# Transformer encoder layer with three gated mixing branches and SiLU feed-forward

A Trainium2 kernel in raw Bass, and a series of changes to it. Each change is traced through the code, then its result is given.

The Sync engine streams 300 weight pieces from HBM through the four slots of `raw`. Activation rounds each piece into `weight_hi`, Vector subtracts to form `weight_lo`, and the tensor engine sums the three products high·high, high·low and low·high in PSUM. Pieces fill numbered groups that alternate between `pair[0]` and `pair[1]`. Activation or Vector takes each finished group and raises `pair_free`, and the tensor engine starts group g only after group g − 2 has been taken. Pool does elementwise side work, and hand-written semaphores order the engines, and most dependent instructions of one engine too.

## The inputs

The reference program's inputs, by name, type and shape:

~~~text
x: float32 [1, 256, 2048]
mem: float32 [1, 256, 2048]
positions: int32 [1, 256]
ln_emb_g: float32 [2048]
ln_emb_b: float32 [2048]
hgrn_lb_logits: float32 [2, 2, 1024]
w_in: float32 [1, 2048, 13376]
hgrn_norm_g: float32 [1, 128]
mla_g_cq: float32 [1, 512]
mla_g_ckv: float32 [1, 512]
mla_w_uq: float32 [1, 512, 1536]
mla_w_ukv: float32 [1, 512, 2048]
mem_w_kv: float32 [1, 2048, 2048]
w_branch: float32 [1, 3, 1024, 2048]
w_o: float32 [1, 2048, 2048]
ln1_g: float32 [1, 2048]
ln1_b: float32 [1, 2048]
w_ffn_gate: float32 [1, 2048, 5632]
w_ffn_up: float32 [1, 2048, 5632]
w_ffn_down: float32 [1, 5632, 2048]
ln2_g: float32 [1, 2048]
ln2_b: float32 [1, 2048]
~~~

## The kernel

This version passes the check below. Parts that the changes do not touch are left out, as marked.

~~~python
from contextlib import ExitStack
import numpy as np
import concourse.bass as bass
from concourse import mybir
F32 = mybir.dt.float32
F32R = mybir.dt.float32r
I32 = mybir.dt.int32
ALU = mybir.AluOpType
ACT = mybir.ActivationFunctionType
P = 128
D = 2048
T = 256
TT = T // P
KD = D // P
BW = 1024
NB = BW // P
RANK = 512
KR = RANK // P
HEADS = 8
NOPE, ROPE, VD = 128, 64, 128
HALF = ROPE // 2
MEM_HEADS, MEM_HD = 4, 256
DFF = 5632
KF = DFF // P
PIECE = 2048
ALPHA = 2.0 ** 0.25
LN_EPS, RMS_EPS = 1e-5, 1e-6
MLA_SCALE = float(NOPE + ROPE) ** -0.5
MEM_SCALE = float(MEM_HD) ** -0.5
ROPE_THETA = 10000.0
LEVELS = 8
PI_A, PI_B = 6.28125, 0.0019350051879882812
PI_C = 2 * np.pi - PI_A - PI_B
ROUND = 12582912.0
PHASES = [("mem_k", 8), ("mem_v", 8), ("c_q", 4), ("c_kv", 4), ("f_fw", 8), ("f_bw", 8), ("q_hg", 8), ("i_hg", 8),
          ("uq_nope", 2), ("uq_rope", 1), ("uk", 2), ("uv", 2), ("k_rope", 1), ("q_mem", 8), ("g_hg", 8),
          ("gates", 48), ("branch", 24), ("w_o", 16), ("ffn", 88), ("down", 44)]
FIRST = {}
PIECES = 0
for _name, _count in PHASES:
    FIRST[_name] = PIECES
    PIECES += _count
GROUPS = {"mem_k": 4, "mem_v": 2, "q_mem": 4, "g_hg": 4, "f_fw": 4, "f_bw": 4, "q_hg": 4, "i_hg": 2, "c_q": 2, "c_kv": 2,
          "uq_nope": 4, "uq_rope": 2, "uk": 4, "uv": 2, "k_rope": 1, "gates": 12, "branch": 12, "w_o": 4, "ffn": 22,
          "down": 4}
GROUP = {}
_g = 0
for _name, _count in PHASES:
    GROUP[_name] = _g
    _g += GROUPS[_name]
TWO_BY_256 = ("gates", "branch", "ffn")
U_KM, U_VM, U_QM, U_G, U_GATES = 0, 4, 8, 12, 16
LOOK = 2
UNITS = U_GATES + 24
STATS_SLOT, NORM_SLOT = 6, 8
CONST_SLOT = 16
LN_SLOT = 11
HG_SLOT, HG_STEPS, PAIRS = FIRST["i_hg"] + 1, 13, 4
HG_END = HG_SLOT + HG_STEPS * PAIRS + 3
ATTN_SLOTS = [FIRST["q_mem"] + 4 + 4 * u for u in range(HEADS)] + [HG_END + 10 + 3 * u for u in range(MEM_HEADS)]
assert ATTN_SLOTS[-1] + 4 < FIRST["branch"]
UNITS_ATTN = len(ATTN_SLOTS)
class Nth:
    def __init__(self, c, i=None, step=0):
        self.c, self.i, self.step = c, i, step
    def __add__(self, k):
        return Nth(self.c + k, self.i, self.step)
    def at(self, m):
        assert self.step % m == 0
        return self.c % m
    def over(self, m):
        assert self.step % m == 0
        return self.c // m if self.i is None else self.i * (self.step // m) + self.c // m
    def value(self):
        return self.over(1)
def hg_count(pair, step):
    return 11 * pair + (step if step < 10 else 10)
def encoder_program(nc, stream, mem_t, x, pos, ln_rows, lb_logits, hg_gain, c_gains, inv_freq, identity, level_masks,
                    head_mask, out):
    scratch = nc.dram_tensor("scratch", (UNITS, P, 512), F32, kind="Internal").ap()
    h_scratch = nc.dram_tensor("h_scratch", (T, D), F32, kind="Internal").ap()
    KB = 1024
    base = -(-nc.sbuf_base // 128) * 128
    def at(name, kb, shape, dt=F32):
        return nc.alloc_sbuf_tensor_at(name, [P] + shape, dt, offset=base + int(kb * KB))
# ... lines 86 to 151 left out
    def cols(a, b):
        return small[:, a:b]
# ... lines 154 to 168 left out
    with ExitStack() as ctx:
        pair = [ctx.enter_context(nc.psum_tensor(f"pair{i}", [P, 2, 512], F32)) for i in range(2)]
        side = [ctx.enter_context(nc.psum_tensor(f"side{i}", [P, 512], F32)) for i in range(4)]
        def sem(name):
            return ctx.enter_context(nc.semaphore(name))
# ... lines 174 to 248 left out
        out_rows = sem("out_rows")
        merge_part = sem("merge_part")
        out_done = sem("out_done")
        block = ctx.enter_context(nc.Block())
        def turn_bank(b, k0):
            if k0 and b >= 6:
                return side[b - 6][:]
            if k0 and b >= 4:
                return pair[(GROUP["w_o"] + 3) % 2][:, b - 4, :]
            return side[b % 4][:]
        def unit_at(n, later):
            return ATTN_SLOTS.index(n - later) if n - later in ATTN_SLOTS else None
        def wait_taken(eng, g):
            g = g if isinstance(g, Nth) else Nth(g)
            eng.wait_ge(pair_free[g.at(2)], g.over(2) + 1)
        def hg_at(n, later):
            k = n - later - HG_SLOT
            return divmod(k, HG_STEPS) if 0 <= k < HG_STEPS * PAIRS else None
        @block.sync
        def _(sp):
            def phase(name, pattern, **sizes):
                return stream[FIRST[name]:FIRST[name] + dict(PHASES)[name]].rearrange(pattern, **sizes)
            def columns_of_two(n):
                half = 4 * 256
                for name in TWO_BY_256:
                    j = n.c - FIRST[name]
                    if 0 <= j < dict(PHASES)[name]:
                        if name == "gates":
                            c, b, q = j // 12, j // 4 % 3, j % 4
                            src = phase(name, "(c h b f) p e -> c b f p h e", h=2, b=3, f=2)[c, b, q // 2]
                        elif name == "branch":
                            c, b, q = j // 6, j // 2 % 3, j % 2
                            src = phase(name, "(c h b) p e -> c b p h e", h=2, b=3)[c, b]
                        else:
                            c, m, q = j // 8, j // 4 % 2, j % 4
                            src = phase(name, "(c h m f) p e -> m f c p h e", h=2, m=2, f=2)[m, q // 2]
                            src = src[c] if n.i is None else src[bass.ds(n.i, 1)].rearrange("o p h e -> p (o h) e")
                        return src[:, :, q % 2 * half:(q % 2 + 1) * half]
            def load(n):
                if n.c >= 4:
                    sp.wait_ge(piece_used, (n + -3).value())
                part = columns_of_two(n)
                if part is None:
                    src, dst = stream[n.c] if n.i is None else stream[bass.ds(n.value(), 1)]\
                        .rearrange("o p c -> p (o c)"), raw[:, n.at(4), :]
                else:
                    src, dst = part, raw[:, n.at(4), :].rearrange("p (h c) -> p h c", h=2)
                sp.dma_start(dst, src).then_inc(raw_full[n.at(4)], 16)
            def loads(a, b):
                rounds = (b - a) // 4
                if rounds > 1 and b <= FIRST["gates"]:
                    with sp.Fori(0, rounds) as i:
                        for j in range(4):
                            load(Nth(a + j, i, 4))
                    a += 4 * rounds
                for n in range(a, b):
                    load(Nth(n))
            def gain_and_bias(dst, row, r, done):
                sp.dma_start(dst[:, r, :], ln_rows[row + r:row + r + 1, :].to_broadcast([P, D])).then_inc(done, 16)
            for c in range(8):
                two = slice(2 * c, 2 * c + 2)
                sp.dma_start(mem_raw[:, two, :], mem_t[:, two, :]).then_inc(mem_in[c], 16)
                if c == 0:
                    load(Nth(0))
                if c == 3:
                    load(Nth(1))
            loads(2, 5)
            for t in range(TT):
                sp.dma_start(h_tok[:, t, :], x[t * P:(t + 1) * P, :]).then_inc(x_in[t], 16)
                load(Nth(5 + t))
            load(Nth(7))
            for r in range(2):
                gain_and_bias(ln0_rows, 0, r, rows_in)
# ... lines 322 to 343 left out
            for k, (unit, dst) in enumerate(((U_QM, q_mem[:].rearrange("p (u b) t -> p u (b t)", b=2)),
                                             (U_KM, k_mem[:].rearrange("p (u b) t -> p u (b t)", b=2)),
                                             (U_VM, v_mem[:].rearrange("p j t c -> p (j t) c")))):
                sp.dma_start(dst, scratch[unit:unit + 4].rearrange("u p c -> p u c")).then_inc(mem_back, 16)
                load(Nth(HG_END + 10 + k))
            first = FIRST["branch"]
            loads(HG_END + 13, first)
            for k in range(12):
# ... lines 352 to 358 left out
                if k >= 3:
                    wait_taken(sp, GROUP["branch"] + k - 3)
                unit = U_GATES + 2 * k
                sp.dma_start(gate[:, k % 3], scratch[unit:unit + 2].rearrange("u p c -> p u c"))\
                    .then_inc(gate_full[k % 3], 16)
            first = FIRST["w_o"]
            loads(first, first + 4)
            sp.wait_ge(merged_l, 8)
            sp.wait_ge(h_saved, 32)
            for c in range(4):
                part = slice(c * 512, (c + 1) * 512)
                sp.dma_start(z[:, :, part], h_scratch.rearrange("(t p) d -> p t d", p=P)[:, :, part])\
                    .then_inc(z_in[c], 16)
                load(Nth(first + 4 + c))
            for r in range(2):
                gain_and_bias(ln1_rows, 2, r, rows1_in)
                load(Nth(first + 8 + r))
            loads(first + 10, FIRST["ffn"])
            with sp.Fori(0, 11) as i:
                for j in range(8):
                    load(Nth(FIRST["ffn"] + j, i, 8))
            loads(FIRST["down"], FIRST["down"] + 4)
            sp.wait_ge(piece_used, FIRST["down"])
            for r in range(2):
                gain_and_bias(ln2_rows, 4, r, rows2_in)
                load(Nth(FIRST["down"] + 4 + r))
            loads(FIRST["down"] + 6, PIECES)
            for t in range(TT):
                for c in range(4):
                    part = slice(c * 512, (c + 1) * 512)
                    sp.wait_ge(out_rows, 4 * t + c + 1)
                    sp.dma_start(out[t * P:(t + 1) * P, part], z[:, t, part]).then_inc(out_done, 16)
            sp.wait_ge(out_done, 16 * 4 * TT)
        @block.gpsimd
        def _(pool):
            pool.memset(ones[:], 1.0).then_inc(ones_set, 1)
            def hg_pack_k(p, s):
                k = hg_count(p, s)
                dst = k_hat[:, k % 2]
                if s in (10, 12):
                    return
                if k >= 2:
                    pool.wait_ge(hg_mult, k - 1)
                if s == 11:
                    pool.wait_ge(hg_taken, hg_count(p, 9) + 1)
                    o = q_hg[:, 2 * p:2 * p + 2, :]
                    pool.tensor_tensor(dst, o, o, ALU.mult).then_inc(hg_packed_k, 1)
                    return
                if s == 9:
                    return
                pool.wait_ge(hg_made, 8 * p + max(s, 1))
                if s == 0:
                    pool.tensor_tensor(dst, pre_c[:], pre_d[:], ALU.add).then_inc(hg_packed_k, 1)
                    return
                w = 1 << (s - 1)
                for hand, src in ((0, pre_c), (1, pre_d)):
                    last = pool.tensor_copy(
                        dst.rearrange("p h (b e c) -> p (h b) e c", e=2, c=w)[:, :, hand, :],
                        src[:].rearrange("p h (b e c) -> p (h b) e c", e=2, c=w)[:, :, hand, :])
                last.then_inc(hg_packed_k, 1)
            for j in range(2):
                for g in range(2):
                    wait_taken(pool, GROUP["c_q"] + 2 * j + g)
                if j:
                    pool.wait_ge(c_summed, j)
                c = c_raw[:, KR * j:KR * (j + 1), :]
                pool.tensor_tensor(c_sq[:], c, c, ALU.mult).then_inc(c_squared, 1)
            for n in range(HG_SLOT, HG_END + 1):
                now = hg_at(n, 0)
                if now:
                    hg_pack_k(*now)
        @block.scalar
        def _(act):
            steps = [0]
            def chain(ins):
                steps[0] += 1
                ins.then_inc(act_step, 1)
                act.wait_ge(act_step, steps[0])
            def split_hi(n):
                act.wait_ge(raw_full[n.at(4)], (Nth(n.c // 4, n.i, n.step // 4).value() + 1) * 16)
                act.activation(weight_hi[:, n.at(4), :], raw[:, n.at(4), :], ACT.Copy).then_inc(h_ready, 1)
            def ended(n):
                act.wait_ge(piece_used, n.value() if isinstance(n, Nth) else n)
            def spill_group(n, g, unit, token_major=False):
                ended(n)
                for j in range(2 if token_major else 1):
# ... lines 445 to 459 left out
                    act.dma_start(scratch[w], spill[:, w % 4, :]).then_inc(spilled[w % 4], 16)
            def take(n, g, dst, func, columns=T):
                ended(n)
                act.activation(dst, pair[g % 2][:, :, 0:columns], func).then_inc(pair_free[g % 2], 1)
            for c in range(8):
                two = slice(2 * c, 2 * c + 2)
                act.wait_ge(mem_in[c], 16)
                act.activation(mem_hi[:, two, :], mem_raw[:, two, :], ACT.Copy).then_inc(mem_h, 1)
                if c in (0, 3):
                    split_hi(Nth(c // 3))
            split_hi(Nth(2))
            def swap_halves(blocks):
                for h in range(2):
                    for r in range(2):
                        to, of = 2 * HALF * h + HALF * r, 2 * HALF * h + HALF * (1 - r)
                        act.dma_start(rope_swapped[to:to + HALF, 0:blocks, :], rope_x[of:of + HALF, 0:blocks, :])\
                            .then_inc(swapped, 16)
            def root(k):
                act.wait_ge(var_ready, k + 1)
                r = rstd[:, k % 2:k % 2 + 1]
                act.activation(r, r, ACT.Sqrt).then_inc(root_ready, 1)
            def turned_part(b, k0):
                act.wait_ge(turned, k0 + b + 1)
                t, k = b // 4, 4 * (b % 4)
                act.activation(act_hi[:, k:k + 4, t * P:(t + 1) * P],
                               turn_bank(b, k0).rearrange("p (k t) -> p k t", k=4), ACT.Copy).then_inc(turned_h, 1)
            def load_table(func):
                act.activation(spare, hgain, func)
            def slot(n):
# ... lines 489 to 552 left out
                if n == FIRST["k_rope"] + 1:
                    act.wait_ge(q_rotated, 1)
                    ended(n)
                    g = GROUP["k_rope"]
                    act.activation(rope_x[:, 0, :], pair[g % 2][:, 0, 0:T], ACT.Copy).then_inc(pair_free[g % 2], 1)
                    wait_taken(act, g)
                    swap_halves(1)
# ... lines 560 to 579 left out
                if n == HG_END + 2:
                    act.wait_ge(g_back, 16)
                    act.activation(g_hg[:], g_hg[:], ACT.Sigmoid).then_inc(g_open, 1)
                if n == HG_END + 4:
                    act.wait_ge(hg_gated, 1)
                    act.activation(yh_hi[:], q_hg[:], ACT.Copy).then_inc(yh_h, 1)
                attention(n)
            def attention(n):
# ... lines 588 to 619 left out
            def turned_merged(c):
                for t in range(TT):
                    act.wait_ge(m_turned, 2 * c + t + 1)
                    act.activation(act_hi[:, 4 * c:4 * c + 4, t * P:(t + 1) * P],
                                   side[(2 * c + t) % 4][:].rearrange("p (k t) -> p k t", k=4), ACT.Copy)\
                       .then_inc(merged_h, 1)
# ... lines 626 to 650 left out
            def turned_ff(c):
                for t in range(TT):
                    act.wait_ge(ff_turned, c * 2 + (t + 1))
                    act.activation(ff_hi[:, bass.ds(c * 4, 4), t * P:(t + 1) * P],
                                   side[t][:].rearrange("p (k t) -> p k t", k=4), ACT.Copy).then_inc(ff_h, 1)
            def ffn_columns(i, first):
                def nth(k):
                    return Nth(k) if first else Nth(k, i, 8)
                n, g = FIRST["ffn"], GROUP["ffn"]
                load_table(ACT.Silu)
                for j in range(8):
# ... lines 662 to 664 left out
                    if j == 3:
                        ended(nth(n + 4))
                        wait_taken(act, Nth(g - 1) if first else Nth(g - 1, i, 2))
                        act.activation(silu[:], pair[g % 2][:], ACT.Silu).then_inc(pair_free[g % 2], 1)
            ffn_columns(0, True)
            with act.Fori(1, 11) as i:
# ... lines 671 to 680 left out
        def _(dve):
            steps = [0]
            def chain(ins):
                steps[0] += 1
                ins.then_inc(dve_step, 1)
                dve.wait_ge(dve_step, steps[0])
            def split_lo(n):
                dve.wait_ge(h_ready, (n + 1).value())
                dve.tensor_tensor(weight_lo[:, n.at(4), :], raw[:, n.at(4), :], weight_hi[:, n.at(4), :].bitcast(F32),
                                  ALU.subtract).then_inc(l_ready, 1)
# ... lines 691 to 697 left out
            split_lo(Nth(2))
            def part_stats(t, c, src):
                return dve.bn_stats(stats[:, t, c, :], src[:, t, c * 512:(c + 1) * 512])
            def row_stats(k, last):
                t = k % 2
                chain(last)
                chain(dve.bn_aggr(mv[:, t, :], stats[:, t, :, :].rearrange("p c k -> p (c k)")))
                dve.tensor_scalar(rstd[:, t:t + 1], mv[:, t, 1:2], LN_EPS, None, ALU.add).then_inc(var_ready, 1)
            def invert_root(k):
                dve.wait_ge(root_ready, k + 1)
                r = rstd[:, k % 2:k % 2 + 1]
                chain(dve.reciprocal(r, r))
            def norm_part(t, c, src, rows, done):
                part = slice(c * 512, (c + 1) * 512)
                v = src[:, t, part]
                chain(dve.scalar_tensor_tensor(out=v, in0=v, scalar=mv[:, t, 0:1], in1=rows[:, 0, part],
                                               op0=ALU.subtract, op1=ALU.mult))
                dve.scalar_tensor_tensor(out=v, in0=v, scalar=rstd[:, t:t + 1], in1=rows[:, 1, part], op0=ALU.mult,
                                         op1=ALU.add).then_inc(done, 1)
            def lo_of_turned(b, k0):
                t, k = b // 4, 4 * (b % 4)
                dve.wait_ge(turned_h, k0 + b + 1)
                dve.tensor_tensor(act_lo[:, k:k + 4, t * P:(t + 1) * P],
                                  turn_bank(b, k0).rearrange("p (k t) -> p k t", k=4),
                                  act_hi[:, k:k + 4, t * P:(t + 1) * P].bitcast(F32), ALU.subtract)\
                   .then_inc(turned_l, 1)
            def lower_bounds(first):
                if first:
                    dve.wait_ge(const_in, 16 * 7)
# ... lines 727 to 736 left out
            def angles():
# ... lines 738 to 747 left out
                dve.tensor_scalar(turns, turns, -1.0, float(np.pi / 2), ALU.mult, ALU.add).then_inc(angle, 1)
            def rotate(dst, blocks, k):
                dve.wait_ge(swapped, 64 * (k + 1))
                c, s = (a[:].rearrange("p (o t) -> p o t", o=1).to_broadcast([P, blocks, T]) for a in (cos, sin))
                x, other = rope_x[:, 0:blocks, :], rope_swapped[:, 0:blocks, :]
                dve.tensor_tensor(x, x, c, ALU.mult)
                dve.tensor_tensor(other, other, s, ALU.mult).then_inc(rope_turned, 1)
                dve.wait_ge(rope_turned, k + 1)
                return dve.scalar_tensor_tensor(out=dst, in0=other, scalar=rope_sign, in1=x, op0=ALU.mult, op1=ALU.add)
            def hg_make(p, s):
# ... lines 758 to 764 left out
                if s == 0:
                    if p == 0:
                        for g in (2, 3):
                            wait_taken(dve, GROUP["q_hg"] + g)
                        dve.wait_ge(f_done, 8)
                    dve.tensor_scalar(pre_c[:], f_fw[:, hs, :], -1.0, 1.0, ALU.mult, ALU.add)
                    dve.tensor_scalar(pre_d[:], f_bw[:, hs, :], -1.0, 1.0, ALU.mult, ALU.add)
                    dve.tensor_tensor(pre_a[:], q_hg[:, hs, :], f_fw[:, hs, :], ALU.mult)
                    dve.tensor_tensor(pre_b[:], q_hg[:, hs, :], f_bw[:, hs, :], ALU.mult).then_inc(hg_made, 1)
                    return
                if s == 1:
# ... lines 776 to 779 left out
                def totals(tot, f):
                    if s == 2:
                        return f[:, hs, :].rearrange("p h (b e) -> p (h b) e", e=2)
                    at_ = 2 * T - 4 * T // w
                    flat = tot[:].rearrange("p h t -> p (h t)")
                    return flat[:, at_:at_ + 2 * T // w].rearrange("p (b e) -> p b e", e=2)
                def blocks(a, hand):
                    return a[:].rearrange("p h (b e c) -> p (h b) e c", e=2, c=w)[:, :, hand, :]
# ... lines 788 to 821 left out
            def hg_norm(p):
                dve.wait_ge(hg_root, p + 1)
                chain(dve.reciprocal(hg_rs[:], hg_rs[:]))
                o = q_hg[:, 2 * p:2 * p + 2, :]
                dve.scalar_tensor_tensor(out=o, in0=o, scalar=hgain, in1=hg_rs[:], op0=ALU.mult, op1=ALU.mult)\
                   .then_inc(hg_normed, 1)
# ... lines 828 to 843 left out
            def attention_lo(n):
                u = unit_at(n, 4)
                if u is not None:
                    dve.wait_ge(y_h, u + 1)
                    if u < HEADS:
                        dve.tensor_tensor(ym_lo[:, u, :], side[3][:, 0:T], ym_hi[:, u, :].bitcast(F32), ALU.subtract)\
                           .then_inc(y_l, 1)
                    else:
                        b = 2 * (u - HEADS)
                        dve.tensor_tensor(yc_lo[:, b:b + 2, :], side[3][:].rearrange("p (k t) -> p k t", k=2),
                                          yc_hi[:, b:b + 2, :].bitcast(F32), ALU.subtract).then_inc(y_l, 1)
            def slot(n):
# ... lines 856 to 924 left out
                if n == HG_END + 3:
                    dve.wait_ge(g_open, 1)
                    dve.wait_ge(hg_normed, 4)
                    dve.tensor_tensor(q_hg[:], q_hg[:], g_hg[:], ALU.mult).then_inc(hg_gated, 1)
                if n == HG_END + 5:
                    dve.wait_ge(yh_h, 1)
                    dve.tensor_tensor(yh_lo[:], q_hg[:], yh_hi[:].bitcast(F32), ALU.subtract).then_inc(yh_l, 1)
                attention_lo(n)
            for n in range(1, FIRST["branch"]):
                slot(n)
            n = FIRST["branch"]
            split_lo(Nth(n + LOOK))
            g0 = GROUP["branch"]
            def lo_of_merged(c):
                for t in range(TT):
                    dve.wait_ge(merged_h, 2 * c + t + 1)
                    hi = act_hi[:, 4 * c:4 * c + 4, t * P:(t + 1) * P]
                    dve.tensor_tensor(act_lo[:, 4 * c:4 * c + 4, t * P:(t + 1) * P],
                                      side[(2 * c + t) % 4][:].rearrange("p (k t) -> p k t", k=4), hi.bitcast(F32),
                                      ALU.subtract).then_inc(merged_l, 1)
            for k in range(12):
                c, b = divmod(k, 3)
                split_lo(Nth(n + 1 + LOOK + 2 * k))
                if c and b == 0:
                    lo_of_merged(c - 1)
                acc, group = merged[:, c % 2], g0 + k
                dve.wait_ge(piece_used, n + 2 * k + 2)
                dve.wait_ge(gates_open, k + 1)
                if b == 2:
                    dve.wait_ge(merge_part, c + 1)
                dst = acc if b == 0 else product[:]
                dve.tensor_tensor(dst, pair[group % 2][:], gate[:, k % 3], ALU.mult).then_inc(pair_free[group % 2], 1)
                wait_taken(dve, group)
                if b:
                    dve.tensor_tensor(acc, acc, product[:], ALU.add).then_inc(merge_part if b == 1 else merged_sum, 1)
                split_lo(Nth(n + 2 + LOOK + 2 * k))
            n = FIRST["w_o"]
            g0 = GROUP["w_o"]
            def residual(g, c):
                zc = z[:, :, c * 512:(c + 1) * 512]
                dve.scalar_tensor_tensor(out=zc, in0=zc, scalar=ALPHA, in1=pair[g % 2][:], op0=ALU.mult, op1=ALU.add)\
                   .then_inc(pair_free[g % 2], 1)
                wait_taken(dve, g)
                for t in range(TT):
                    last = part_stats(t, c, z)
                return last
            def last_residual(g, k):
                t = k % 2
                zc = z[:, t, 3 * 512:4 * 512]
                ins = dve.scalar_tensor_tensor(out=zc, in0=zc, scalar=ALPHA, in1=pair[g % 2][:, t, :], op0=ALU.mult,
                                               op1=ALU.add)
                if t == 0:
                    chain(ins)
                else:
                    ins.then_inc(pair_free[g % 2], 1)
                    wait_taken(dve, g)
                row_stats(k, part_stats(t, 3, z))
# ... lines 982 to 1011 left out
            def lo_of_ff(c):
                for t in range(TT):
                    dve.wait_ge(ff_h, c * 2 + (t + 1))
                    dst = bass.ds(c * 4, 4)
                    dve.tensor_tensor(ff_lo[:, dst, t * P:(t + 1) * P],
                                      side[t][:].rearrange("p (k t) -> p k t", k=4),
                                      ff_hi[:, dst, t * P:(t + 1) * P].bitcast(F32), ALU.subtract).then_inc(ff_l, 1)
            def ffn_columns(i, first):
                def nth(k):
                    return Nth(k) if first else Nth(k, i, 8)
                n, g = FIRST["ffn"], GROUP["ffn"]
                for j in range(8):
                    split_lo(nth(n + 1 + LOOK + j))
                    if j == 0 and not first:
                        lo_of_ff(i - 1)
                dve.wait_ge(piece_used, nth(n + 8).value())
                wait_taken(dve, Nth(g) if first else Nth(g, i, 2))
                dve.tensor_tensor(ff[:], pair[(g + 1) % 2][:], silu[:], ALU.mult).then_inc(pair_free[(g + 1) % 2], 1)
            ffn_columns(0, True)
            with dve.Fori(1, 11) as i:
# ... lines 1032 to 1053 left out
        def _(pe):
            def begin(n):
                pe.wait_ge(l_ready, n.value() + 1)
            def begin_group(g):
                g = g if isinstance(g, Nth) else Nth(g)
                if g.c >= 2:
                    wait_taken(pe, g + -2)
            def features(n, out, width, column, kts, k0, hi, lo, first, last, parts=None):
                w_hi = weight_hi[:, n.at(4), :].rearrange("p (k c) -> p k c", c=width)
                w_lo = weight_lo[:, n.at(4), :].rearrange("p (k c) -> p k c", c=width)
                for k in range(kts):
                    f = slice(column, column + P)
                    a = k0 + k
                    if parts and k % 2 == 0:
                        pe.wait_ge(parts, a // 2 + 1)
                    pe.matmul(out, w_hi[:, k, f], hi[:, a, :], start=first and k == 0, stop=False)
                    pe.matmul(out, w_hi[:, k, f], lo[:, a, :], start=False, stop=False)
                    mm = pe.matmul(out, w_lo[:, k, f], hi[:, a, :], start=False, stop=last and k == kts - 1)
                return mm
            def tokens(n, g, k0, hi, lo, first, last, tiles=(0, 1)):
                two = any(0 <= n.c - FIRST[name] < dict(PHASES)[name] for name in TWO_BY_256)
                columns = "p (h k c) -> p k h c" if two else "p (k h c) -> p k h c"
                w_hi = weight_hi[:, n.at(4), :].rearrange(columns, h=2, c=256)
                w_lo = weight_lo[:, n.at(4), :].rearrange(columns, h=2, c=256)
                begin(n)
                for t in tiles:
                    out = pair[g % 2][:, t, :].rearrange("p (h c) -> p h c", h=2)
                    for k in range(4):
                        tok = slice(t * P, (t + 1) * P)
                        pe.matmul(out, hi[:, k0 + k, tok], w_hi[:, k, :], start=first and k == 0, stop=False)
                        pe.matmul(out, hi[:, k0 + k, tok], w_lo[:, k, :], start=False, stop=False)
                        mm = pe.matmul(out, lo[:, k0 + k, tok], w_hi[:, k, :], start=False, stop=last and k == 3)
                return mm
            def f_piece(n, g, half, hi, lo, halves=2, parts=None, between=None):
                begin(n)
                if half == 0:
                    begin_group(g)
                for b in range(2):
                    mm = features(n, pair[g.at(2)][:, b, 0:T], 256, b * P, 8, 8 * half, hi, lo, half == 0,
                                  half == halves - 1, parts if b == 0 else None)
                    if b == 0 and between:
                        between()
                mm.then_inc(piece_used, 1)
            def t_piece(n, g, quarter, quarters, hi, lo, between=None):
                if quarter == 0:
                    begin_group(g)
                g = g.at(2) if isinstance(g, Nth) else g
                first, last = quarter == 0, quarter == quarters - 1
                if between:
                    tokens(n, g, 4 * quarter, hi, lo, first, last, (0,))
# ... lines 1104 to 1119 left out
            def four_blocks(n, g, hi, lo, k0):
                begin(n)
                for b in range(4):
                    if b % 2 == 0:
                        begin_group(g + b // 2)
                    mm = features(n, pair[(g + b // 2) % 2][:, b % 2, 0:T], 512, b * P, 4, k0, hi, lo, True, True)
                mm.then_inc(piece_used, 1)
            def turn(b, src, k0, rows):
                t, k = b // 4, 4 * (b % 4)
                if b == 0 and not k0:
# ... lines 1130 to 1168 left out
            def attention(n):
# ... lines 1170 to 1195 left out
                if u is not None:
# ... lines 1197 to 1212 left out
                    mm.then_inc(scored, 1)
            def after(n):
                if LN_SLOT <= n < LN_SLOT + 4:
                    for b in (2 * (n - LN_SLOT), 2 * (n - LN_SLOT) + 1):
                        turn(b, h_tok, 0, h_done)
                for j in range(2):
                    if n == FIRST["c_q"] + 4 + 4 * j:
                        pe.wait_ge(ones_set, 1)
                        pe.wait_ge(c_squared, j + 1)
                        if j:
                            pe.wait_ge(c_var, j)
                        for b in range(KR):
                            mm = pe.matmul(side[2][:, 0:T], ones[:], c_sq[:, b, :], start=b == 0, stop=b == KR - 1)
                        mm.then_inc(c_summed, 1)
                now = hg_at(n, 1)
                if now:
                    hg_multiply(*now)
                attention(n)
            def f_phase(name, count, hi, lo):
                for j in range(count):
                    n = FIRST[name] + j
                    parts = mem_l if name == "mem_k" and j < 2 else None
                    f_piece(Nth(n), Nth(GROUP[name] + j // 2), j % 2, hi, lo, parts=parts)
                    after(n)
            def t_phase(name, count, quarters, hi, lo):
                for j in range(count):
                    n = FIRST[name] + j
                    t_piece(Nth(n), GROUP[name] + j // quarters, j % quarters, quarters, hi, lo)
                    after(n)
            f_phase("mem_k", 8, mem_hi, mem_lo)
            t_phase("mem_v", 8, 4, mem_hi, mem_lo)
            pe.wait_ge(turned_l, 8)
            f_phase("c_q", 4, act_hi, act_lo)
            f_phase("c_kv", 4, act_hi, act_lo)
            f_piece(Nth(FIRST["f_fw"]), Nth(GROUP["f_fw"]), 0, act_hi, act_lo)
            after(FIRST["f_fw"])
            f_piece(Nth(FIRST["f_fw"] + 1), Nth(GROUP["f_fw"]), 1, act_hi, act_lo)
            f_piece(Nth(FIRST["f_fw"] + 2), Nth(GROUP["f_fw"] + 1), 0, act_hi, act_lo)
            f_piece(Nth(FIRST["f_fw"] + 3), Nth(GROUP["f_fw"] + 1), 1, act_hi, act_lo)
            with pe.Fori(0, 5) as i:
                for j in range(4):
                    f_piece(Nth(FIRST["f_fw"] + 4 + j, i, 4), Nth(GROUP["f_fw"] + 2 + j // 2, i, 2), j % 2, act_hi,
                            act_lo)
            t_phase("i_hg", 8, 4, act_hi, act_lo)
            for name, c in (("uq_nope", 0), ("uq_rope", 0), ("uk", 1)):
                pe.wait_ge(c_lo_done, c + 1)
                for j in range(GROUPS[name] // 2):
                    n = FIRST[name] + j
                    four_blocks(Nth(n), GROUP[name] + 2 * j, c_hi, c_lo, KR * c)
                    after(n)
            for j in range(2):
                n = FIRST["uv"] + j
                begin_group(GROUP["uv"] + j)
                tokens(Nth(n), GROUP["uv"] + j, KR, c_hi, c_lo, True, True).then_inc(piece_used, 1)
                after(n)
            begin_group(GROUP["k_rope"])
            n = Nth(FIRST["k_rope"])
            begin(n)
            features(n, pair[GROUP["k_rope"] % 2][:, 0, 0:T], P, 0, KD, 0, act_hi, act_lo, True, True)\
                .then_inc(piece_used, 1)
# ... lines 1273 to 1277 left out
            pe.wait_ge(y_l, UNITS_ATTN)
            def turn_tokens(src, bank):
                for j in range(4):
                    mm = pe.transpose(bank[:, j * P:(j + 1) * P], src[:, j * P:(j + 1) * P], ident[:])
                return mm
            def turn_merged(c):
                pe.wait_ge(merged_sum, c + 1)
                for t in range(TT):
                    if c >= 2:
                        pe.wait_ge(merged_l, 2 * c + t - 3)
                    turn_tokens(merged[:, c % 2, t, :], side[(2 * c + t) % 4]).then_inc(m_turned, 1)
# ... lines 1289 to 1301 left out
            def turn_first_tile(q):
                if q >= 2:
                    for b in (2 * q - 4, 2 * q - 3):
                        turn(b, z, 8, h_done)
            begin_group(GROUP["w_o"] + 3)
            tile_by_tile(FIRST["w_o"] + 16, GROUP["w_o"] + 3, 4, 4, act_hi, act_lo, turn_first_tile)
            def turn_second_tile(*bs):
                for b in bs:
                    turn(b, z, 8, h_done)
            turn_second_tile(4, 5)
            def turn_ff(c):
                pe.wait_ge(pair_free[(GROUP["ffn"] + 1) % 2], Nth(GROUP["ffn"] + 1).over(2) + 1 + c)
                for t in range(TT):
                    turn_tokens(ff[:, t, :], side[t]).then_inc(ff_turned, 1)
# ... lines 1316 to 1334 left out
def _pieces(inputs):
# ... lines 1336 to 1339 left out
    for name, width in (("q", BW), ("i", BW), ("f_fw", BW), ("f_bw", BW), ("g", BW), ("c_q", RANK), ("c_kv", RANK),
                        ("k_rope", ROPE), ("q_mem", BW), ("gates", 3 * D)):
        begin[name] = at
        at += width
    def cut(w, k0, kts, columns):
        part = w[k0 * P:(k0 + kts) * P]
        part = part[:, columns]
        return part.reshape(kts, P, -1).transpose(1, 0, 2).reshape(P, PIECE)
    def features(w, c0, width):
        for c in range(c0, c0 + width, 256):
            for half in range(2):
                yield cut(w, 8 * half, 8, slice(c, c + 256))
    def tokens(w, c0, width, quarters=4):
        for c in range(c0, c0 + width, 512):
            for q in range(quarters):
                yield cut(w, 4 * q, 4, slice(c, c + 512))
# ... lines 1356 to 1359 left out
    ukv = heads[:, None] * (NOPE + VD)
    yield from features(w_mem, 0, BW)
    yield from tokens(w_mem, BW, BW)
    yield from features(w_in, begin["c_q"], RANK)
    yield from features(w_in, begin["c_kv"], RANK)
    for name in ("f_fw", "f_bw", "q"):
        yield from features(w_in, begin[name], BW)
    yield from tokens(w_in, begin["i"], BW)
    for four in range(2):
        yield cut(w_uq, 0, KR, nope[4 * four:4 * four + 4].ravel())
    yield cut(w_uq, 0, KR, rope.ravel())
    for part in (0, NOPE):
        for four in range(2):
            yield cut(w_ukv, 0, KR, (ukv + part + np.arange(P))[4 * four:4 * four + 4].ravel())
    yield cut(w_in, 0, KD, np.tile(begin["k_rope"] + np.arange(ROPE), 2))
    yield from features(w_in, begin["q_mem"], BW)
    yield from features(w_in, begin["g"], BW)
    for c in range(0, D, 256):
        for b in range(3):
            yield from features(w_in, begin["gates"] + b * D + c, 256)
    for c in range(0, D, 256):
        for b in range(3):
            yield cut(w_branch[b], 0, 8, slice(c, c + 256))
    yield from tokens(w_o, 0, D)
    for c in range(0, DFF, 256):
        yield from features(w_gate, c, 256)
        yield from features(w_up, c, 256)
    yield from tokens(w_down, 0, D, KF // 4)
def kernel(**inputs):
    import concourse.bacc as bacc
    from concourse.bass_utils import run_bass_kernel_spmd
    inputs = {name: np.asarray(a) for name, a in inputs.items()}
    stream = np.empty((PIECES, P, PIECE), np.float32)
    n = 0
    for n, piece in enumerate(_pieces(inputs)):
        stream[n] = piece
    assert n == PIECES - 1
    def per_partition(a):
        return np.ascontiguousarray(np.moveaxis(a.reshape(a.shape[:-1] + (-1, P)), -1, 0).reshape(P, -1))
    bits = np.arange(P)[:, None] ^ np.arange(P)[None, :]
    masks = np.stack([(bits >> level) == 1 for level in range(LEVELS - 1)], axis=1).astype(np.int32)
    arrays = {
        "stream": stream,
        "mem_t": np.ascontiguousarray(inputs["mem"][0].T.reshape(KD, P, T).transpose(1, 0, 2)),
        "x": np.ascontiguousarray(inputs["x"][0]),
        "pos": np.ascontiguousarray(inputs["positions"]),
        "ln_rows": np.stack([inputs["ln_emb_g"], inputs["ln_emb_b"], inputs["ln1_g"][0], inputs["ln1_b"][0],
                             inputs["ln2_g"][0], inputs["ln2_b"][0]]),
        "lb_logits": per_partition(inputs["hgrn_lb_logits"]),
        "hg_gain": np.ascontiguousarray(inputs["hgrn_norm_g"][0][:, None]),
        "c_gains": per_partition(np.stack([inputs["mla_g_cq"][0], inputs["mla_g_ckv"][0]])),
        "inv_freq": np.tile((np.float32(ROPE_THETA) ** (-np.arange(HALF, dtype=np.float32) / np.float32(HALF)))
                            .astype(np.float32), 4)[:, None],
        "identity": np.eye(P, dtype=np.float32),
        "level_masks": masks,
        "head_mask": np.stack([np.tile(np.repeat([-1, 1], HALF), 2), np.repeat([1, 0], ROPE),
                               np.repeat([0, 1], ROPE)], axis=1).astype(np.float32),
    }
    nc = bacc.Bacc("TRN2", target_bir_lowering=False, num_devices=1, dynamic_dma_scratch_size=1024)
    args = [nc.dram_tensor(f"in_{name}", a.shape, mybir.dt.from_np(a.dtype), kind="ExternalInput").ap()
            for name, a in arrays.items()]
    out = nc.dram_tensor("out", (T, D), F32, kind="ExternalOutput").ap()
    encoder_program(nc, *args, out)
    r = run_bass_kernel_spmd(nc, [{f"in_{name}": a for name, a in arrays.items()}], core_ids=[0])
    return r.results[0]["out"].reshape(1, T, D)
~~~

## The check

Each version is built for the chip and then run in the instruction-level simulator with its race detector on. The run must end, and the outputs must be finite and agree with the reference within bounds. A version can fail by a data race (a PSUM bank conflict among them), a semaphore race, a deadlock, NaN or inf, wrong values, a read of memory that it has not written, or a refusal by the build. The simulator fills memory that was never written with NaN and refuses most reads of bytes that still belong to an earlier tile.

## Change 1, to the kernel above

~~~diff
--- before.py
+++ after.py
@@ -40,7 +40,7 @@
 for _name, _count in PHASES:
     FIRST[_name] = PIECES
     PIECES += _count
-GROUPS = {"mem_k": 4, "mem_v": 2, "q_mem": 4, "g_hg": 4, "f_fw": 4, "f_bw": 4, "q_hg": 4, "i_hg": 2, "c_q": 2, "c_kv": 2,
+GROUPS = {"mem_k": 4, "mem_v": 2, "q_mem": 4, "g_hg": 4, "f_fw": 4, "f_bw": 4, "q_hg": 4, "i_hg": 2, "c_q": 1, "c_kv": 1,
           "uq_nope": 4, "uq_rope": 2, "uk": 4, "uv": 2, "k_rope": 1, "gates": 12, "branch": 12, "w_o": 4, "ffn": 22,
           "down": 4}
 GROUP = {}
~~~

The change sets the `GROUPS` entries of `c_q` and `c_kv` from 2 to 1, so the `GROUP` numbers of all later phases fall. Two things are to be checked: whether each group number still stands for exactly one fill of `pair`, so that `begin_group` counts every earlier take in `pair_free`, and whether the Pool engine's `wait_taken` calls cover all of `c_raw` before squaring it.

`GROUP["c_q"]` stays 6, while `GROUP["c_kv"]` becomes 7 and `GROUP["f_fw"]` 8. `f_phase` still passes `GROUP[name] + j // 2`, so `c_q` fills groups 6 and 7 with pieces 16 to 19, and `c_kv` fills groups 7 and 8 with pieces 20 to 23. Number 7 stands for two fills of `pair[1]`. At piece 20 `begin_group` calls `wait_taken(pe, g + -2)` for group 5, which is `pair_free[1] >= 3`. The take of the first group 7 is the fourth increment, and `begin` adds only the split weights.

Activation's `take` of that first fill is held by `ended(n)` until `piece_used` is 20, and then reads `pair[1]`. The tensor engine is free to write piece 20 into the same banks meanwhile, which the Trainium skill's PSUM page calls a collision. Piece 24 repeats the fault with group 8.

The Pool waits name groups 6 to 9 as in the kernel, counts 4, 4, 5 and 5, and two fills per pair supply them. The unordered read of `pair[1]` at piece 20 decides.

Verdict: it fails with a data race.

Result: the version failed with a data race.

~~~text
PsumBankConflict: PSUM bank conflict (core 0): Activation READ(pair1) and the earlier PE WRITE(pair1) both use PSUM bank 2, partitions 0-31, and nothing orders them: the earlier instruction is PE instruction #819 and engine Activation is only synchronized with PE instructions through #800. Two engines may not access one 2048-byte PSUM bank within the same 32-partition quadrant at the same time, reads included and whether or not their bytes overlap (here partitions 0-127 on PE and 0-127 on Activation): the bank is one single-ported RAM per partition and the hardware does not arbitrate. On trn2 the NEFF runs to completion and NRT reports TRAINIUM_NC_ERROR_TYPE_PSUM_COLLISION (NRT_EXEC_COMPLETED_WITH_ERR, code 1004), a colliding read can return corrupted data and a colliding Activation or DVE write is mostly dropped; measured for every pairing of a PE write, an Activation read or write and a DVE read or write in one block, clean across quadrants and across banks. Order the two with a semaphore wait, or put them on different banks. (neuron-cc's scheduler fences such pairs, in a pass concourse does not run; Tile serializes the accesses to each PSUM bank.)
[cut]
~~~

## Change 2, to the kernel above

~~~diff
--- before.py
+++ after.py
@@ -1242,11 +1242,13 @@
             f_phase("mem_k", 8, mem_hi, mem_lo)
             t_phase("mem_v", 8, 4, mem_hi, mem_lo)
             pe.wait_ge(turned_l, 8)
-            f_phase("c_q", 4, act_hi, act_lo)
-            f_phase("c_kv", 4, act_hi, act_lo)
+            t_phase("c_q", 4, 4, act_hi, act_lo)
+            t_phase("c_kv", 4, 4, act_hi, act_lo)
+            pe.wait_ge(ones_set, 1)
             f_piece(Nth(FIRST["f_fw"]), Nth(GROUP["f_fw"]), 0, act_hi, act_lo)
             after(FIRST["f_fw"])
             f_piece(Nth(FIRST["f_fw"] + 1), Nth(GROUP["f_fw"]), 1, act_hi, act_lo)
+            after(FIRST["f_fw"] + 1)
             f_piece(Nth(FIRST["f_fw"] + 2), Nth(GROUP["f_fw"] + 1), 0, act_hi, act_lo)
             f_piece(Nth(FIRST["f_fw"] + 3), Nth(GROUP["f_fw"] + 1), 1, act_hi, act_lo)
             with pe.Fori(0, 5) as i:
~~~

The change runs the `c_q` and `c_kv` matmuls through `t_phase`, and adds a wait on `ones_set` and a call of `after`. Two things are to be checked: whether `tokens` reads the packed pieces and leaves `pair` in the layout that `c_raw` needs, and whether every group of `c_q` and `c_kv` that is waited for and taken is filled.

On the host `features(w_in, begin["c_q"], RANK)` packs a piece as eight k tiles of 256 columns. `tokens` on the tensor engine views the same 2048 words as `"p (k h c) -> p k h c"`, four k tiles of 512 columns, and puts tokens on the partitions, whereas the `ones` matmul sums `c_sq` over partitions as features. The layout is wrong, but values are compared only when the run has ended, and a race comes sooner.

`t_phase` passes `GROUP[name] + j // quarters` with 4 quarters, so pieces 16 to 19 all go to group 6 in `pair[0]`, and group 7 gets none. Activation is unchanged, and `GROUPS` still gives `c_q` two groups over four pieces, so the take of group 6 waits in `ended(n)` for `piece_used` 18.

`t_piece` calls `begin_group` only at `quarter == 0`, so pieces 18 and 19 write `pair[0]` without waiting for that take. Activation reads those banks for `c_raw` while the tensor engine still writes them, a collision by the Trainium skill's PSUM page.

Verdict: it fails with a data race.

Result: the version failed with a data race.

~~~text
PsumBankConflict: PSUM bank conflict (core 0): Activation READ(pair0) and the earlier PE WRITE(pair0) both use PSUM bank 0, partitions 0-31, and nothing orders them: the earlier instruction is PE instruction #685 and engine Activation is only synchronized with PE instructions through #656. Two engines may not access one 2048-byte PSUM bank within the same 32-partition quadrant at the same time, reads included and whether or not their bytes overlap (here partitions 0-127 on PE and 0-127 on Activation): the bank is one single-ported RAM per partition and the hardware does not arbitrate. On trn2 the NEFF runs to completion and NRT reports TRAINIUM_NC_ERROR_TYPE_PSUM_COLLISION (NRT_EXEC_COMPLETED_WITH_ERR, code 1004), a colliding read can return corrupted data and a colliding Activation or DVE write is mostly dropped; measured for every pairing of a PE write, an Activation read or write and a DVE read or write in one block, clean across quadrants and across banks. Order the two with a semaphore wait, or put them on different banks. (neuron-cc's scheduler fences such pairs, in a pass concourse does not run; Tile serializes the accesses to each PSUM bank.)
[cut]
~~~

## Change 3, to the kernel above

~~~diff
--- before.py
+++ after.py
@@ -48,7 +48,6 @@
 for _name, _count in PHASES:
     GROUP[_name] = _g
     _g += GROUPS[_name]
-TWO_BY_256 = ("gates", "branch", "ffn")
 U_KM, U_VM, U_QM, U_G, U_GATES = 0, 4, 8, 12, 16
 LOOK = 2
 UNITS = U_GATES + 24
@@ -266,37 +265,14 @@
             return divmod(k, HG_STEPS) if 0 <= k < HG_STEPS * PAIRS else None
         @block.sync
         def _(sp):
-            def phase(name, pattern, **sizes):
-                return stream[FIRST[name]:FIRST[name] + dict(PHASES)[name]].rearrange(pattern, **sizes)
-            def columns_of_two(n):
-                half = 4 * 256
-                for name in TWO_BY_256:
-                    j = n.c - FIRST[name]
-                    if 0 <= j < dict(PHASES)[name]:
-                        if name == "gates":
-                            c, b, q = j // 12, j // 4 % 3, j % 4
-                            src = phase(name, "(c h b f) p e -> c b f p h e", h=2, b=3, f=2)[c, b, q // 2]
-                        elif name == "branch":
-                            c, b, q = j // 6, j // 2 % 3, j % 2
-                            src = phase(name, "(c h b) p e -> c b p h e", h=2, b=3)[c, b]
-                        else:
-                            c, m, q = j // 8, j // 4 % 2, j % 4
-                            src = phase(name, "(c h m f) p e -> m f c p h e", h=2, m=2, f=2)[m, q // 2]
-                            src = src[c] if n.i is None else src[bass.ds(n.i, 1)].rearrange("o p h e -> p (o h) e")
-                        return src[:, :, q % 2 * half:(q % 2 + 1) * half]
             def load(n):
                 if n.c >= 4:
                     sp.wait_ge(piece_used, (n + -3).value())
-                part = columns_of_two(n)
-                if part is None:
-                    src, dst = stream[n.c] if n.i is None else stream[bass.ds(n.value(), 1)]\
-                        .rearrange("o p c -> p (o c)"), raw[:, n.at(4), :]
-                else:
-                    src, dst = part, raw[:, n.at(4), :].rearrange("p (h c) -> p h c", h=2)
-                sp.dma_start(dst, src).then_inc(raw_full[n.at(4)], 16)
+                src = stream[n.c] if n.i is None else stream[bass.ds(n.value(), 1)].rearrange("o p c -> p (o c)")
+                sp.dma_start(raw[:, n.at(4), :], src).then_inc(raw_full[n.at(4)], 16)
             def loads(a, b):
                 rounds = (b - a) // 4
-                if rounds > 1 and b <= FIRST["gates"]:
+                if rounds > 1:
                     with sp.Fori(0, rounds) as i:
                         for j in range(4):
                             load(Nth(a + j, i, 4))
@@ -373,11 +349,7 @@
             for r in range(2):
                 gain_and_bias(ln1_rows, 2, r, rows1_in)
                 load(Nth(first + 8 + r))
-            loads(first + 10, FIRST["ffn"])
-            with sp.Fori(0, 11) as i:
-                for j in range(8):
-                    load(Nth(FIRST["ffn"] + j, i, 8))
-            loads(FIRST["down"], FIRST["down"] + 4)
+            loads(first + 10, FIRST["down"] + 4)
             sp.wait_ge(piece_used, FIRST["down"])
             for r in range(2):
                 gain_and_bias(ln2_rows, 4, r, rows2_in)
@@ -1071,13 +1043,11 @@
                     mm = pe.matmul(out, w_lo[:, k, f], hi[:, a, :], start=False, stop=last and k == kts - 1)
                 return mm
             def tokens(n, g, k0, hi, lo, first, last, tiles=(0, 1)):
-                two = any(0 <= n.c - FIRST[name] < dict(PHASES)[name] for name in TWO_BY_256)
-                columns = "p (h k c) -> p k h c" if two else "p (k h c) -> p k h c"
-                w_hi = weight_hi[:, n.at(4), :].rearrange(columns, h=2, c=256)
-                w_lo = weight_lo[:, n.at(4), :].rearrange(columns, h=2, c=256)
+                w_hi = weight_hi[:, n.at(4), :].rearrange("p (k c) -> p k c", c=512)
+                w_lo = weight_lo[:, n.at(4), :].rearrange("p (k c) -> p k c", c=512)
                 begin(n)
                 for t in tiles:
-                    out = pair[g % 2][:, t, :].rearrange("p (h c) -> p h c", h=2)
+                    out = pair[g % 2][:, t, :]
                     for k in range(4):
                         tok = slice(t * P, (t + 1) * P)
                         pe.matmul(out, hi[:, k0 + k, tok], w_hi[:, k, :], start=first and k == 0, stop=False)
@@ -1374,16 +1344,16 @@
     yield cut(w_in, 0, KD, np.tile(begin["k_rope"] + np.arange(ROPE), 2))
     yield from features(w_in, begin["q_mem"], BW)
     yield from features(w_in, begin["g"], BW)
-    for c in range(0, D, 256):
+    for c in range(0, D, 512):
         for b in range(3):
-            yield from features(w_in, begin["gates"] + b * D + c, 256)
-    for c in range(0, D, 256):
+            yield from tokens(w_in, begin["gates"] + b * D + c, 512)
+    for c in range(0, D, 512):
         for b in range(3):
-            yield cut(w_branch[b], 0, 8, slice(c, c + 256))
+            yield from tokens(w_branch[b], c, 512, 2)
     yield from tokens(w_o, 0, D)
-    for c in range(0, DFF, 256):
-        yield from features(w_gate, c, 256)
-        yield from features(w_up, c, 256)
+    for c in range(0, DFF, 512):
+        yield from tokens(w_gate, c, 512)
+        yield from tokens(w_up, c, 512)
     yield from tokens(w_down, 0, D, KF // 4)
 def kernel(**inputs):
     import concourse.bacc as bacc
~~~

The change packs the `gates`, `branch` and `ffn` pieces 512 columns wide on the host, and drops the code that assembled them from 256-column pieces. Two things are to be checked: whether the order and layout from `_pieces` match what `tokens` reads for each group, and whether the `Fori` in `loads` gives every piece the right `raw` slot, `raw_full` semaphore and `piece_used` count.

For four k tiles and 512 columns, `cut` stores the tiles one after another in each partition, 2048 words, which is what `"p (k c) -> p k c"` with `c=512` reads. `gates` yields 4 × 3 × 4 = 48 pieces, `branch` 4 × 3 × 2 = 24 and `ffn` 11 × 8 = 88, the counts in `PHASES`. Their order is c, then b or gate/up, then quarter, as the removed `j // 12, j // 4 % 3, j % 4` had it. Quarter q holds k tiles from 4q, the `4 * quarter` of `t_piece`. The output is 512 fp32, one bank.

In `loads` the step is 4, so `n.at(4)` is `(a + j) % 4` in every trip, and `value()` is a + j + 4i. The wait `piece_used` ≥ piece − 3 means that the slot's previous holder, piece − 4, has been used. `loads(first + 10, FIRST["down"] + 4)` covers 162 to 259: 24 trips reach 257, and 258 and 259 follow. Pieces come once and in order, so piece n is load n // 4 + 1 of its `raw_full`, the count `split_hi` waits for.

Verdict: it passes the check.

Result: the version passed the check.
